# A change to a kernel

A Trainium2 kernel in Tile for eight cores. Each change is traced through the code before it is run; then its result is given, and at the end why.

## The inputs

From the reference program:

~~~python
D_MODEL = 2048
BATCH = 1
SEQ = 256
DEPTH = 1
PLE_DIM = 256
ATTN_HEADS = 8
ATTN_HEAD_DIM = 128
ATTN_BLOCK = 128
MLSTM_HEADS = 4
MLSTM_QK_DIM = 128
MLSTM_V_DIM = 256
MLSTM_CHUNK = 64
CONV_WIDTH = 4
ATTN_WIDTH = ATTN_HEADS * ATTN_HEAD_DIM
MLSTM_QK_WIDTH = MLSTM_HEADS * MLSTM_QK_DIM
MLSTM_WIDTH = MLSTM_HEADS * MLSTM_V_DIM
MIX_WIDTH = ATTN_WIDTH + MLSTM_WIDTH
D_FF = -(-8 * D_MODEL // (3 * 256)) * 256
IN_WIDTHS = (ATTN_WIDTH, ATTN_WIDTH, ATTN_WIDTH, ATTN_HEADS,
             MLSTM_QK_WIDTH, MLSTM_QK_WIDTH, MLSTM_WIDTH, MLSTM_HEADS, MLSTM_HEADS, MLSTM_WIDTH)
IN_COLS = sum(IN_WIDTHS)
EPS = 1e-6
kernel_name = 'fox_mlstm_parallel_hybrid_block'
_first_inputs = setup_float32
_narrow_inputs = setup_float32
~~~

The reference program's inputs, by name, type and shape, before any split over the cores:

~~~text
x: bfloat16 [1, 256, 2048]
p: bfloat16 [1, 1, 256, 256]
w_norm_mix: bfloat16 [1, 2048]
w_in: bfloat16 [1, 2048, 6160]
fox_f_bias: bfloat16 [1, 8]
q_norm_w: bfloat16 [1, 128]
k_norm_w: bfloat16 [1, 128]
mlstm_conv_w: bfloat16 [1, 4, 1024]
mlstm_conv_b: bfloat16 [1, 1024]
mlstm_i_bias: bfloat16 [1, 4]
mlstm_f_bias: bfloat16 [1, 4]
mlstm_out_norm_w: bfloat16 [1, 1024]
w_out: bfloat16 [1, 2048, 2048]
w_norm_ffn: bfloat16 [1, 2048]
w_ffn_gate: bfloat16 [1, 2048, 5632]
w_ffn_up: bfloat16 [1, 2048, 5632]
w_ffn_down: bfloat16 [1, 5632, 2048]
w_norm_ple: bfloat16 [1, 2048]
w_ple_gate: bfloat16 [1, 2048, 2048]
w_ple_proj: bfloat16 [1, 256, 2048]
w_ple_post_norm: bfloat16 [1, 2048]
~~~

## The kernel

This version passes the check below.

~~~python
import concourse.bass as bass
from concourse import mybir
from concourse.replica_groups import get_cc_xor_peer_info, get_hbm_peer
BF = mybir.dt.bfloat16
F32 = mybir.dt.float32
ALU = mybir.AluOpType
ACTF = mybir.ActivationFunctionType
AX = mybir.AxisListType
GROUPS = [list(range(8))]
EPS = 1e-6
QS = 128 ** -0.5
BIG = 1e30
D = 2048
NFF = 704
def input_shard_spec():
    c = ("core_a", "core_b", "hbm")
    q = ("hbm", "core_a", "core_b")
    pair = ("core_a", "core_b")
    return {
        "x": (None, None, "hbm"),
        "w_norm_mix": (None, "hbm"),
        "w_in": (None, "hbm", None),
        "fox_f_bias": (None, c),
        "mlstm_i_bias": (None, pair),
        "mlstm_f_bias": (None, pair),
        "mlstm_out_norm_w": (None, c),
        "w_out": (None, None, q),
        "w_norm_ffn": (None, q),
        "w_ffn_gate": (None, None, c),
        "w_ffn_up": (None, None, c),
        "w_ffn_down": (None, c, None),
        "w_norm_ple": (None, q),
        "w_ple_gate": (None, None, q),
        "w_ple_proj": (None, None, q),
        "w_ple_post_norm": (None, q),
    }
class InOrder:
    def __init__(self, tc, eng):
        self.tc, self.eng, self.last, self.on = tc, eng, None, True
    def __getattr__(self, name):
        fn = getattr(self.eng, name)
        def call(*a, **k):
            one = fn(*a, **k)
            ins = getattr(one, "ins", None)
            if ins is not None:
                if self.on and self.last is not None:
                    self.tc.add_manual_dep(ins, self.last, mybir.DependencyInfo(mybir.DependencyClass.NoSync,
                                                                                mybir.DependencyReason.DATA))
                self.last = ins.name
            return one
        return call
def kernel(tc, ins, outs):
    nc = tc.nc
    out = outs[0][0]
    V, A, PE, GP, SP = nc.vector, nc.scalar, nc.tensor, nc.gpsimd, nc.sync
    with tc.sbuf_pool(name="sb", bufs=1) as sb, tc.sbuf_pool(name="wk", bufs=2) as wk, tc.sbuf_pool(name="ov", bufs=1) as ov, \
            tc.psum_pool(name="ps", bufs=5) as ps, tc.psum_pool(name="pq", bufs=1) as pq, tc.psum_pool(name="pt", bufs=2) as pt:
        def T(name, shape, dt=F32):
            return sb.tile(shape, dt, name=name)
        def O(name, kb, shape, dt=F32):
            return ov.tile(shape, dt, name=name, offset=int(kb * 1024))
        def P(name, shape=(128, 512), dt=F32):
            return ps.tile(list(shape), dt, name=name, tag="acc")
        def PQ(name, shape=(128, 512), dt=F32):
            return pq.tile(list(shape), dt, name=name, tag="own")
        def PT(name, shape, dt=BF):
            return pt.tile(list(shape), dt, name=name, tag="tp")
        mm = PE.matmul
        tsl = [slice(0, 128), slice(128, 256)]
        rvg = T("rvg", [128, 8])
        rvq = [T(f"rvq{t}", [128, 2, 1, 128]) for t in range(2)]
        rvc = T("rvc", [128, 6, 128])
        rvm = [T("rvm0", [128, 2, 128])[:], rvc[:, 0:2, :]]
        rvv = [T("rvv0", [128, 3, 128])[:], rvc[:, 3:6, :]]
        rvo = [T("rvo0", [128, 1, 128])[:], rvc[:, 2:3, :]]
        m1 = [T(f"m1{h}", [128, 256], BF) for h in range(2)]
        e1 = [T(f"e1{h}", [128, 8, 256], BF) for h in range(2)]
        m2 = [T(f"m2{h}", [128, 258 + 4 * h], BF) for h in range(2)]
        e2 = [T(f"e2{h}", [128, 8, 258 + 4 * h], BF) for h in range(2)]
        m3 = [T(f"m3{h}", [128, 8, 256], BF) for h in range(2)]
        e3 = [e1[h][:, :, 0:256] for h in range(2)]
        m4 = [T(f"m4{h}", [128, 258 + 2 * h], BF) for h in range(2)]
        m5 = [T(f"m5{h}", [128, 256], BF) for h in range(2)]
        shared = [rvg[:]] + [r[:] for r in rvq + e1 + e2] + [rvm[0], rvv[0], rvo[0], rvc[:]]
        with tc.collective(replica_groups=GROUPS, shared_outs=shared, sems=24) as cc:
            body(tc, ins, out, T, O, P, PQ, PT, wk, cc, rvg, rvq, rvc, rvm, rvv, rvo, m1, e1, m2, e2, m3, e3, m4, m5)
def body(tc, ins, out, T, O, P, PQ, PT, wk, cc, rvg, rvq, rvc, rvm, rvv, rvo, m1, e1, m2, e2, m3, e3, m4, m5):
    nc = tc.nc
    GP, SP = nc.gpsimd, nc.sync
    V, A, PE = (InOrder(tc, e) for e in (nc.vector, nc.scalar, nc.tensor))
    mm = PE.matmul
    tsl = [slice(0, 128), slice(128, 256)]
    def swap(i, dst, src, ns=1500):
        for arm in tc.SwitchCoreId([mybir.EngineType.Pool]):
            pr = get_hbm_peer(arm.pa)
            cc.remote_dma(dst, src, remote_sem=cc.sems[i], pid=pr.peer_pid, routing_id=pr.peer_routing_id,
                          dma_engine_mask=pr.peer_dma_mask)
        cc.wait_inc(cc.sems[i], 16, acquire=[dst], expected_ns=ns)
    hist = []
    NOSYNC = mybir.DependencyInfo(mybir.DependencyClass.NoSync, mybir.DependencyReason.DATA)
    SYNC = mybir.DependencyInfo(mybir.DependencyClass.Sync, mybir.DependencyReason.DATA)
    def bulk(dst, src, after=None, depth=4):
        one = SP.dma_start(out=dst, in_=src)
        if hist:
            tc.add_manual_dep(one.ins, hist[-1], NOSYNC)
        if len(hist) >= depth:
            tc.add_manual_dep(one.ins, hist[-depth], SYNC)
        if after is not None:
            tc.add_manual_dep(one.ins, after, SYNC)
        hist.append(one.ins.name)
    warm = T("warm", [128, 128], BF)
    with tc.high_priority():
        V.memset(warm[:], 0.0)
    wu = P("wu")
    def warmup(n):
        for _ in range(n):
            mm(wu[:, 0:128], warm[:], warm[:], start=True, stop=True)
    xsrc = ins["x"][0].rearrange("(t p) d -> p t d", p=128)
    x = O("x", 24, [128, 2, 1024], BF)
    prm = T("prm", [8, 128], BF)
    bias = T("bias", [128, 3], BF)
    prm2 = T("prm2", [12, 128], BF)
    SP.dma_start(out=x[:, 0, :], in_=xsrc[:, 0, :])
    nc.scalar.dma_start(out=prm[:], in_=ins["w_norm_mix"][0].rearrange("(k p) -> k p", p=128))
    nc.scalar.dma_start(out=x[:, 1, :], in_=xsrc[:, 1, :])
    pid = SP.partition_id()
    j2 = pid // 2
    pidA = nc.scalar.partition_id()
    bA, oA = (pidA + 1) % 2, pidA % 2
    gcols = (pidA // 2) * 2 + bA, pidA // 2 + 12, pidA // 2 + 8, pidA
    pidV = nc.vector.partition_id()
    bV = (pidV + 1) % 2
    nc.scalar.preload_act_table_set("natural_log_exp_and_others")
    wsrc = ins["w_in"][0].rearrange("(k p) c -> p k c", p=128)
    wb = {}
    woff = {"aq": 0, "ak": 4, "mq": 8, "mk": 10, "mv": 12, "av": 16, "mo": 20}
    wg = T("wg", [128, 8, 16], BF)
    def load_in(nm, off, n, parts, **how):
        wb[nm] = O("w_" + nm, woff[nm], [128, 8, n], BF)
        m = 8 // parts
        for i in range(parts):
            bulk(wb[nm][:, i * m:(i + 1) * m, :], wsrc[:, i * m:(i + 1) * m, bass.ds(off, n)], **how)
    load_in("aq", j2 * 256, 256, 2)
    for i, goff in enumerate((3072, 5128)):
        SP.dma_start(out=wg[:, :, 8 * i:8 * i + 8], in_=wsrc[:, :, goff:goff + 8])
    load_in("ak", j2 * 256 + 1024, 256, 2)
    load_in("mq", j2 * 128 + 3080, 128, 2)
    load_in("mk", j2 * 128 + 3592, 128, 2)
    load_in("mv", j2 * 256 + 4104, 256, 2)
    load_in("av", j2 * 256 + 2048, 256, 2, depth=3)
    pin = T("pin", [128, 2, 256], BF)
    wpp = T("wpp", [128, 2, 256], BF)
    wo = T("wo", [128, 16, 256], BF)
    wosrc = ins["w_out"][0].rearrange("(k p) c -> p k c", p=128)
    rows = T("rows", [128, 3, 256], BF)
    gsrc = ins["w_ffn_gate"][0].rearrange("(k p) c -> p k c", p=128)
    usrc = ins["w_ffn_up"][0].rearrange("(k p) c -> p k c", p=128)
    wgu = []
    for c0, n in ((0, 384), (384, 320)):
        wgu.append(T(f"wgu{len(wgu)}", [128, 16, 2, n], BF))
    def load_gu(i, k):
        c0, n = ((0, 384), (384, 320))[i]
        dep = 4 if i == 0 else 3 if k < 4 else 6
        ks = slice(k, k + 2) if i else slice(k % 8 * 2 + k // 8, k % 8 * 2 + k // 8 + 3, 2)
        bulk(wgu[i][:, ks, 0, :], gsrc[:, ks, c0:c0 + n], depth=dep)
        bulk(wgu[i][:, ks, 1, :], usrc[:, ks, c0:c0 + n], depth=dep)
    def load_row(i, nm):
        bulk(rows[:, i, :], ins[nm][0:1, :].partition_broadcast(128), depth=4 if i == 0 else 7)
    ident = T("ident", [128, 128])
    with tc.high_priority():
        GP.memset(ident[:], 1.0)
        GP.affine_select(ident[:], ident[:], pattern=[[-1, 128]], compare_op=ALU.is_equal, fill=0.0, base=0,
                         channel_multiplier=1)
    identb = T("identb", [128, 128], BF)
    V.tensor_copy(identb[:], ident[:])
    ones = T("ones", [128, 128])
    V.memset(ones[:], 1.0)
    onesb = T("onesb", [128, 128], BF)
    V.memset(onesb[:], 1.0 / 128)
    onecb = T("onecb", [128, 1], BF)
    V.memset(onecb[:], 1.0)
    zrow = T("zrow", [128, 128])
    V.memset(zrow[:], 0.0)
    epsc = T("epsc", [128, 1])
    V.memset(epsc[:], EPS)
    nhalf = T("nhalf", [128, 8])
    V.memset(nhalf[:], -0.5)
    peer = T("peer", [128, 1])
    V.tensor_copy(peer[:], zrow[:, bass.ds(bV, 1)])
    pidG = GP.partition_id()
    hdG = (pidG // 2) * 128
    for s_ in range(2):
        GP.dma_start(out=prm2[2 + 4 * s_:6 + 4 * s_, :], in_=ins["mlstm_conv_w"][0][:, bass.ds(hdG + 512 * s_, 128)])
        GP.dma_start(out=prm2[10 + s_:11 + s_, :], in_=ins["mlstm_conv_b"][0:1, bass.ds(hdG + 512 * s_, 128)])
    GP.dma_start(out=prm2[0:1, :], in_=ins["q_norm_w"][0:1, :])
    GP.dma_start(out=prm2[1:2, :], in_=ins["k_norm_w"][0:1, :])
    maskp = T("maskp", [128, 128])
    GP.memset(maskp[:], 0.0)
    GP.affine_select(maskp[:], maskp[:], pattern=[[1, 128]], compare_op=ALU.is_ge, fill=BIG, base=0,
                     channel_multiplier=-1)
    maskb = T("maskb", [128, 128], BF)
    GP.memset(maskb[:], 0.0)
    GP.affine_select(maskb[:], maskb[:], pattern=[[-1, 128]], compare_op=ALU.is_ge, fill=-BIG, base=0,
                     channel_multiplier=1)
    up = T("up", [128, 2, 259], BF)
    GP.memset(up[:], 0.0)
    GP.dma_start(out=bias[:, 0:1], in_=ins["fox_f_bias"][0:1, 0:1].partition_broadcast(128))
    GP.dma_start(out=bias[:, 1:2], in_=ins["mlstm_f_bias"][0:1, 0:1].partition_broadcast(128))
    GP.dma_start(out=bias[:, 2:3], in_=ins["mlstm_i_bias"][0:1, 0:1].partition_broadcast(128))
    uext = T("uext", [128, 256], BF)
    nuext = T("nuext", [128, 256], BF)
    GP.memset(uext[:], 1.0)
    GP.affine_select(uext[:, 0:128], uext[:, 0:128], pattern=[[1, 128]], compare_op=ALU.is_ge, fill=0.0, base=0,
                     channel_multiplier=-1)
    onw = T("onw", [128, 128], BF)
    GP.dma_start(out=onw[:], in_=ins["mlstm_out_norm_w"][0:1, :].partition_broadcast(128))
    warmup(24)
    prp = PT("prp", [128, 33])
    PE.transpose(prp[:, 0:8], prm[0:8, :], identb[0:8, 0:8])
    wcol = T("wcol", [128, 8])
    V.tensor_copy(wcol[:], prp[:, 0:8])
    sg = T("sg", [128, 2, 4])
    ssx = sg[:, :, 3:4]
    for t in range(2):
        A.activation(m3[t][:, 0:4, :].rearrange("p a b -> p (a b)"), x[:, t, :], ACTF.Square, accum_out=sg[:, t, 3:4])
    xhi = O("xhi", 28, [128, 8, 256], BF)
    xlo = O("xlo", 32, [128, 8, 256], BF)
    xt = []
    for t in range(2):
        tp = PT("xt", [128, 8, 128])
        for k in range(8):
            PE.transpose(tp[:, k, :], x[:, t, k * 128:(k + 1) * 128], identb[:])
        if t == 0:
            warmup(4)
            for i in range(2):
                c = slice(4 * i, 4 * i + 4)
                V.tensor_tensor(xhi[:, c, tsl[0]], tp[:, c, :], wcol[:, c].rearrange("p (k o) -> p k o", o=1).to_broadcast([128, 4, 128]), ALU.mult)
        else:
            for k in range(8):
                A.activation(xhi[:, k, tsl[1]], tp[:, k, :], ACTF.Copy, scale=wcol[:, k:k + 1])
        for k in range(8):
            V.scalar_tensor_tensor(xlo[:, k, tsl[t]], tp[:, k, :], wcol[:, k:k + 1], xhi[:, k, tsl[t]], ALU.mult, ALU.subtract)
    xs = T("xs", [128, 2, 256], BF)
    wgs = T("wgs", [128, 8, 4], BF)
    for i, c_ in enumerate(gcols):
        A.copy(wgs[:, :, i:i + 1], wg[:, :, bass.ds(c_, 1)])
    A.copy(xs[:], x[:, :, bass.ds(pidA // 2 * 256, 256)])
    V.tensor_scalar(nuext[:], uext[:], -1.0, None, op0=ALU.mult)
    go = T("go", [128, 2, 1])
    def proj_gates():
        gp = P("gp")
        for xx in (xhi, xlo):
            if xx is xlo:
                yield
            for t in range(2):
                for k in range(8):
                    mm(gp[:, 4 * t:4 * t + 4], xx[:, k, tsl[t]], wgs[:, k, :], start=(t == 0 and xx is xhi and k == 0),
                       stop=(t == 1 and xx is xlo and k == 7))
        gpv = gp[:, 0:8].rearrange("p (t c) -> p t c", t=2)
        V.tensor_copy(sg[:, :, 0:3], gpv[:, :, 0:3])
        swap(0, rvg[:], sg[:].rearrange("p t c -> p (t c)"))
        V.tensor_copy(go[:], gpv[:, :, 3:4])
    scol = T("scol", [128, 2, 2])
    emsx, rstd = scol[:, 0, :], scol[:, 1, :]
    cb = [T(f"cb{t}", [128, 8, 128]) for t in range(2)]
    psq = {}
    psm, psp, psv, pso = ([c[:, a:b, :] for c in cb] for a, b in ((0, 2), (2, 3), (3, 7), (7, 8)))
    def proj_qk(t, i):
        nm = ("aq", "ak")[i]
        if i == 0:
            psq[t] = (P, PQ)[t]("p_qk", [128, 2, 2, 128])
        p_ = psq[t]
        for xx in (xhi, xlo):
            for h in range(2):
                for k in range(8):
                    mm(p_[:, i, h, :], wb[nm][:, k, h * 128:(h + 1) * 128], xx[:, k, tsl[t]],
                       start=(i == 0 and h == 0 and xx is xhi and k == 0), stop=(i == 1 and h == 1 and xx is xlo and k == 7))
                if i == 1 and h == 1 and xx is xlo:
                    s_ = wk.tile([128, 2, 1, 128], F32, name="sq_")
                    if t == 0:
                        A.copy(s_[:], p_[:, :, bass.ds(bA, 1), :])
                    else:
                        V.tensor_copy(s_[:], p_[:, :, bass.ds(bV, 1), :])
                    swap(1 + 4 * t, rvq[t][:], s_[:])
                    o_ = psq[t] = wk.tile([128, 2, 1, 128], F32, name="oq_")
                    A.copy(o_[:], p_[:, :, bass.ds(oA, 1), :])
                yield
    def proj_mqk(t):
        p_ = P("p_mqk", [128, 2, 128])
        for i, nm in enumerate(("mq", "mk")):
            for k in range(8):
                mm(p_[:, i, :], wb[nm][:, k, :], xhi[:, k, tsl[t]], start=(k == 0), stop=(k == 7))
            if i == 1:
                s_ = psm[t]
                A.copy(s_, p_[:])
                if t == 0:
                    swap(2, rvm[0], s_)
            yield
    def proj_v(t):
        p_ = P("p_v", [128, 2, 2, 128])
        for i, nm in enumerate(("mv", "av")):
            for k in range(8):
                mm(p_[:, i, :, :].rearrange("p h c -> p (h c)"), xhi[:, k, tsl[t]], wb[nm][:, k, :], start=(k == 0), stop=(k == 7))
                if k == 3:
                    yield
            if i == 1:
                b_ = psv[t].rearrange("p (a b o) c -> p a b o c", a=2, o=1)
                for n_, at in ((0, bA), (1, oA)):
                    A.activation(b_[:, n_], p_[:, :, bass.ds(at, 1), :], ACTF.Copy, scale=rstd[:, t:t + 1])
                if t == 0:
                    swap(3, rvv[0], psv[0][:, 0:3, :])
            yield
    def proj_o(t):
        p_ = P("p_o", [128, 2, 128])
        for k in range(8):
            mm(p_[:].rearrange("p h c -> p (h c)"), xhi[:, k, tsl[t]], wb["mo"][:, k, :], start=(k == 0), stop=(k == 7))
            if k == 3:
                yield
        A.copy(psp[t], p_[:, bass.ds(bA, 1), :])
        if t == 0:
            swap(4, rvo[0], psp[0])
        A.copy(pso[t], p_[:, bass.ds(oA, 1), :])
        yield
    pc = T("pc", [128, 12])
    wqs = T("wqs", [128, 1])
    hcb = T("hcb", [128, 2])
    dg = T("dg", [128, 8, 128], BF)
    def params():
        prp2 = PT("prp2", [128, 33])
        PE.transpose(prp2[:, 0:12], prm2[:], identb[0:12, 0:12])
        A.copy(pc[:], prp2[:, 0:12])
        V.tensor_scalar(wqs[:], pc[:, 0:1], QS, None, op0=ALU.mult)
        V.tensor_scalar(hcb[:], pc[:, 10:12], -1.0, None, op0=ALU.mult)
        for j in range(8):
            if j < 3:
                A.activation(dg[:, j, :], identb[:], ACTF.Copy, scale=pc[:, 2 + j:3 + j])
            else:
                V.tensor_scalar(dg[:, j, :], identb[:], pc[:, 2 + j:3 + j], None, op0=ALU.mult)
    msx = T("msx", [128, 2])
    nrstd = T("nrstd", [128, 2])
    gt = T("gt", [128, 2, 3])
    sh, sl_ = T("sh", [128, 2, 2], BF), T("sl_", [128, 2, 2], BF)
    gh, gl = T("gh", [128, 2, 3], BF), T("gl", [128, 2, 3], BF)
    def split(hi, lo, src):
        V.tensor_copy(hi, src)
        V.tensor_tensor(lo, src, hi, ALU.subtract)
    tmp = {}
    def gates():
        rv = rvg[:].rearrange("p (t c) -> p t c", t=2)
        V.tensor_tensor(msx[:].rearrange("p (t c) -> p t c", c=1), ssx, rv[:, :, 3:4], ALU.add)
        V.tensor_scalar(msx[:], msx[:], 1.0 / D, EPS, op0=ALU.mult, op1=ALU.add)
        lnx = T("lnx", [128, 2])
        A.activation(lnx[:], msx[:], ACTF.Ln)
        A.activation(rstd, lnx[:], ACTF.Exp, scale=-0.5)
        gs_ = tmp["gsum"] = T("gsum", [128, 2, 3])
        V.tensor_tensor(gs_[:, :, 0:1], go[:], rv[:, :, 0:1], ALU.add)
        V.tensor_tensor(gs_[:, :, 1:3], sg[:, :, 1:3], rv[:, :, 1:3], ALU.add)
        V.tensor_scalar(emsx, msx[:], EPS, None, op0=ALU.mult)
    def gates2():
        gs_ = tmp["gsum"]
        split(sh[:], sl_[:], scol[:])
        for t in range(2):
            V.scalar_tensor_tensor(gt[:, t, :], gs_[:, t, :], rstd[:, t:t + 1], bias[:], ALU.mult, ALU.add)
        V.tensor_scalar(nrstd[:], rstd, -1.0, None, op0=ALU.mult)
        gab = T("gab", [128, 2, 2])
        A.activation(gab[:], gt[:, :, 0:2], ACTF.Abs)
        gex = T("gex", [128, 2, 2])
        A.activation(gex[:], gab[:], ACTF.Exp, scale=-1.0)
        gln = T("gln", [128, 2, 2])
        A.activation(gln[:], gex[:], ACTF.Ln, bias=1.0)
        V.scalar_tensor_tensor(gt[:, :, 0:2], gt[:, :, 0:2], 0.0, gln[:], ALU.min, ALU.subtract)
        split(gh[:], gl[:], gt[:])
    def spread(dst, his, los, j, rhs, start, stop):
        for one in (his, los):
            mm(dst, bc(one[:, j[0], j[1]:j[1] + 1]), rhs, start=(start and one is his), stop=(stop and one is los))
    def bc(ap):
        return ap.to_broadcast([128, 128])
    rrow = T("rrow", [128, 128])
    acol = T("acol", [128, 2])
    mrow = T("mrow", [128, 256])
    enm = T("enm", [128, 256])
    enc = T("enc", [128, 2])
    wt = [T("wt0", [128, 1, 128]), T("wt1", [128, 2, 128])]
    def rowscale():
        rrp = tmp["rrp"] = P("rrp")
        for t in range(2):
            spread(rrp[:, tsl[t]], sh, sl_, (1, t), identb[:], True, True)
    ftot = T("ftot", [128, 3])
    def mgates(t):
        ap_ = P("arp")
        a, fr = ap_[:, 0:128], ap_[:, 128:256]
        spread(a, gh, gl, (t, 1), nuext[:, 0:128], True, False)
        spread(a, gh, gl, (t, 2), identb[:], False, True)
        spread(fr, gh, gl, (t, 1), uext[:, 0:128], True, True)
        for one in (gh, gl):
            mm(ap_[:, 256:257], uext[:, 0:128], one[:, t, 1:2], start=(one is gh), stop=(one is gl))
        V.tensor_tensor(acol[:, t:t + 1], gt[:, t, 2:3], ap_[:, 256:257], ALU.subtract)
        tmp["ar", t] = ap_
        mr = mrow[:, tsl[t]]
        if t == 0:
            V.tensor_tensor_scan(mr, a, zrow[:], 0.0, ALU.max, ALU.max)
        else:
            V.tensor_tensor_scan(mr, a, ftot[:, 0:1].to_broadcast([128, 128]), ftot[:, 1:2], ALU.max, ALU.max)
        V.tensor_tensor(wt[t][:, t, :], mr, maskp[:], ALU.add)
        V.tensor_tensor(enm[0:1, tsl[t]], fr[0:1, :], mr[0:1, :], ALU.add)
    def mtotal():
        V.tensor_copy(ftot[:, 0:1], tmp["ar", 0][:, 255:256])
        V.tensor_tensor(ftot[:, 1:2], ftot[:, 0:1], mrow[:, 127:128], ALU.add)
        V.tensor_tensor(ftot[:, 2:3], ftot[:, 0:1], acol[:, 0:1], ALU.add)
    def mgates2(t):
        mr = mrow[:, tsl[t]]
        ap_ = tmp["ar", t]
        A.activation(wt[t][:, t, :], wt[t][:, t, :], ACTF.Exp, scale=-1.0, bias=acol[:, t:t + 1])
        A.activation(enm[0:1, tsl[t]], enm[0:1, tsl[t]], ACTF.Exp, scale=-1.0)
        if t == 1:
            A.activation(wt[1][:, 0, :], mr, ACTF.Exp, scale=-1.0, bias=ftot[:, 2:3])
    def menm(t):
        ap_ = tmp["ar", t]
        mm(ap_[:, 260:261], enm[0:1, tsl[t]], ones[0:1, 0:1], start=True, stop=True)
        V.tensor_copy(enc[:, t:t + 1], ap_[:, 260:261])
    def f32(m, c):
        return m[..., c:c + 2].bitcast(F32)
    qk = T("qk", [128, 2, 256])
    def qkn1(t):
        qr = tmp["qr", t] = wk.tile([128, 2, 128], F32, name="qr")
        V.tensor_tensor(qr[:].rearrange("p i (o c) -> p i o c", o=1), psq[t][:], rvq[t][:], ALU.add)
        tmp["gate"] = V.last
        sq = wk.tile([128, 2, 128], BF, name="sq")
        A.activation(sq[:], qr[:], ACTF.Square)
        tmp["sq", t] = sq
    def qkn1b(t):
        sq = tmp["sq", t]
        qp = tmp["qp", t] = P("qp", [128, 2, 128])
        for i in range(2):
            spread(qp[:, i, :], sh, sl_, (0, t), identb[:], True, False)
            mm(qp[:, i, :], onesb[:], sq[:, i, :], start=False, stop=True)
    def qkn2(t):
        qr, qp = tmp["qr", t], tmp["qp", t]
        rq = wk.tile([128, 2, 128], F32, name="rq")
        A.activation(rq[:], qp[:], ACTF.Ln)
        A.activation(rq[:], rq[:], ACTF.Exp, scale=-0.5)
        yield
        for i in range(2):
            V.scalar_tensor_tensor(qk[:, i, tsl[t]], qr[:, i, :], wqs[:] if i == 0 else pc[:, 1:2], rq[:, i, :],
                                   ALU.mult, ALU.mult)
    vm = T("vm", [128, 2, 257], BF)
    V.memset(vm[:, :, 256:257], 1.0)
    va = T("va", [128, 2, 128], BF)
    def v_sum(t):
        b_ = psv[t]
        V.tensor_tensor(vm[:, t, 0:128], b_[:, 0, :], rvv[t][:, 2, :], ALU.add)
        V.tensor_tensor(vm[:, t, 128:256], b_[:, 2, :], rvv[t][:, 0, :], ALU.add)
        V.tensor_tensor(va[:, t, :], b_[:, 3, :], rvv[t][:, 1, :], ALU.add)
    atn = {}
    def lg1(t):
        n = 128 * (t + 1)
        lp = tmp["lp", t] = P("lp")
        spread(lp[:, 0:n], gh, gl, (0, 0), nuext[:, 0:n], True, False)
        if t == 1:
            spread(lp[:, 128:256], gh, gl, (1, 0), nuext[:, 0:128], False, False)
        mm(lp[:, t * 128:n], identb[:], maskb[:], start=False, stop=False)
        yield
        mm(lp[:, 0:n], qk[:, 0, tsl[t]], qk[:, 1, 0:n], start=False, stop=True)
    def lg2(t):
        n = 128 * (t + 1)
        lp = tmp["lp", t]
        nmx = wk.tile([128, 1], F32, name="nmx")
        V.tensor_reduce(nmx[:], lp[:, 0:n], axis=AX.X, op=ALU.max, negate=True)
        pr = wk.tile([128, 256], F32, name="pr")
        rs = wk.tile([128, 1], F32, name="rs")
        A.activation(pr[:, 0:n], lp[:, 0:n], ACTF.Exp, bias=nmx[:], accum_out=rs[:])
        tmp["pr", t] = pr, rs
    def lg3(t):
        n = 128 * (t + 1)
        pr, rs = tmp["pr", t]
        V.reciprocal(rs[:], rs[:])
        pb = wk.tile([128, 256], BF, name="pb")
        V.tensor_scalar(pb[:, 0:n], pr[:, 0:n], rs[:], None, op0=ALU.mult)
        atn[t] = pb
    def attn_pt(t):
        pb = atn[t]
        ptt = PT("ptt", [128, 2, 128])
        for s in range(t + 1):
            PE.transpose(ptt[:, s, :], pb[:, s * 128:(s + 1) * 128], identb[:])
        pbt = wk.tile([128, 2, 128], BF, name="pbt")
        V.tensor_copy(pbt[:, 0:t + 1, :], ptt[:, 0:t + 1, :])
        atn[t] = pbt
    def attn_pv(t):
        pbt = atn[t]
        op = P("op")
        for s in range(t + 1):
            mm(op[:, 0:128], va[:, s, :], pbt[:, s, :], start=(s == 0), stop=(s == t))
        yield
        A.copy(m1[t][:, 0:128], op[:, 0:128])
    mqk = T("mqk", [128, 2, 256], BF)
    st = [T("st0", [128, 1, 128], BF), T("st1", [128, 2, 128], BF)]
    def cv1(t):
        us = wk.tile([128, 2, 128], F32, name="us")
        V.tensor_tensor(us[:], psm[t], rvm[t], ALU.add)
        V.tensor_tensor(up[:, :, 3 + 128 * t:131 + 128 * t], us[:], (tmp["rrp"][:, 0:128] if t == 0 else rrow[:]).rearrange("p (o c) -> p o c", o=1).to_broadcast([128, 2, 128]), ALU.mult)
        if t == 0:
            V.tensor_copy(rrow[:], tmp["rrp"][:, 128:256])
    def cvz(t):
        zp = tmp["zp", t] = P("zp", [128, 2, 128])
        for i in range(2):
            for j in range(4):
                mm(zp[:, i, :], dg[:, 4 * i + j, :], up[:, i, j + 128 * t:j + 128 * t + 128], start=(j == 0), stop=(j == 3))
    def cv2(t):
        zp = tmp["zp", t]
        th = tmp["th", t] = wk.tile([128, 2, 128], F32, name="th")
        for i in range(2):
            A.activation(th[:, i, :], zp[:, i, :], ACTF.Exp, scale=-1.0, bias=hcb[:, i:i + 1])
        V.tensor_scalar(th[:], th[:], 1e18, None, op0=ALU.min)
        A.activation(th[:], th[:], ACTF.Ln, bias=1.0)
        A.activation(th[:], th[:], ACTF.Exp, scale=-1.0)
    def cv3(t):
        zp, th = tmp["zp", t], tmp["th", t]
        for i in range(2):
            V.scalar_tensor_tensor(mqk[:, i, tsl[t]], zp[:, i, :], pc[:, 10 + i:11 + i], th[:, i, :], ALU.add, ALU.mult)
    def scores(t):
        sp = P("sp", [128, 2, 128])
        for s in range(t + 1):
            mm(sp[:, s, :], mqk[:, 1, tsl[s]], mqk[:, 0, tsl[t]], start=True, stop=True)
        V.scalar_tensor_tensor(st[t][:], sp[:, 0:t + 1, :], QS, wt[t][:], ALU.mult, ALU.mult)
    def nd1(t):
        nd = tmp["nd", t] = P("nd")
        for s in range(t + 1):
            mm(nd[:, 0:257], st[t][:, s, :], vm[:, s, :], start=(s == 0), stop=(s == t))
    def nd2(t):
        nd = tmp["nd", t]
        hd = tmp["hd", t] = wk.tile([128, 8], F32, name="hd")
        hsq = wk.tile([128, 256], F32, name="hsq", tag="junk")
        V.tensor_scalar(hd[:, 0:1], nd[:, 256:257], -1.0, enc[:, t:t + 1], op0=ALU.mult, op1=ALU.max)
        V.tensor_tensor(hd[:, 1:2], nd[:, 256:257], hd[:, 0:1], ALU.max)
        V.scalar_tensor_tensor(hd[:, 2:3], hd[:, 1:2], EPS, hd[:, 1:2], ALU.mult, ALU.mult)
        A.activation(hsq[:], nd[:, 0:256], ACTF.Square, accum_out=hd[:, 3:4])
        A.activation(hd[:, 4:5], hd[:, 3:4], ACTF.Ln, scale=1.0 / 256, bias=hd[:, 2:3])
        A.activation(hd[:, 5:6], hd[:, 4:5], ACTF.Exp, scale=-0.5)
        tmp["exp", t] = A.last
    def nd3(t):
        nd, hd = tmp["nd", t], tmp["hd", t]
        g = tmp["g", t] = wk.tile([128, 128], BF, name="g")
        V.scalar_tensor_tensor(g[:], nd[:, 128:256], hd[:, 5:6], tmp["mog", t][:], ALU.mult, ALU.mult)
    def og1(t):
        mog = tmp["mog", t] = wk.tile([128, 128], F32, name="mog")
        V.tensor_tensor(mog[:].rearrange("p (o c) -> p o c", o=1), pso[t], rvo[t], ALU.add)
    def og2(t):
        mog = tmp["mog", t]
        A.activation(mog[:], mog[:], ACTF.Exp, scale=nrstd[:, t:t + 1])
    def og3(t):
        mog = tmp["mog", t]
        V.tensor_scalar(mog[:], mog[:], 1e18, None, op0=ALU.min)
        A.activation(mog[:], mog[:], ACTF.Ln, bias=1.0)
        A.activation(mog[:], mog[:], ACTF.Exp, scale=-1.0)
    def og4(t):
        mog = tmp["mog", t]
        V.tensor_tensor(mog[:], mog[:], onw[:], ALU.mult)
    def mout(t):
        gT = PT("gT", [128, 128])
        PE.transpose(gT[:], tmp["g", t][:], identb[:])
        V.tensor_copy(m1[t][:, 128:256], gT[:])
    er = T("er", [128, 2, 256])
    def ebranch():
        ptp = PT("ptp", [128, 2, 256])
        for t in range(2):
            for k in range(2):
                PE.transpose(ptp[:, k, tsl[t]], pin[:, t, k * 128:(k + 1) * 128], identb[:])
        pT = T("pT", [128, 2, 256], BF)
        A.copy(pT[:], ptp[:])
        yield
        for t in range(2):
            ep = P("ep")
            for k in range(2):
                mm(ep[:, 0:256], pT[:, k, tsl[t]], wpp[:, k, :], start=(k == 0), stop=(k == 1))
            A.copy(er[:, t, :], ep[:, 0:256])
            junk2 = wk.tile([128, 256], F32, name="junk2", tag="junk")
            A.activation(junk2[:], er[:, t, :], ACTF.Square, accum_out=f32(m2[1], 258 + 2 * t))
    def bcast(i, dst, src):
        raw = mybir.dt.uint16
        cc.remote_dma_broadcast_einops(dst.bitcast(raw), src.bitcast(raw), remote_sem=cc.sems[9 + i], repeat="R p f -> S p R f")
        cc.wait_inc(cc.sems[9 + i], 16, acquire=[dst])
    def a2a(i, dst, src):
        n_ = cc.remote_dma_broadcast_einops(dst, src[:], remote_sem=cc.sems[9 + i], rearrange="R p S f -> S p R f")
        cc.wait_inc(cc.sems[9 + i], n_, acquire=[dst])
    def kslot(e, k):
        kb = k // 2
        return e[:, (kb % 4) * 2 + kb // 4, (k % 2) * 128:(k % 2) * 128 + 128]
    def qblk(r):
        return (r % 2) * 4 + r // 2
    def stat(name, ap, cnt, n_, act_=False, after=None):
        r = T(name, [128, n_])
        V.tensor_scalar(r[:], ap, 1.0 / cnt, EPS, op0=ALU.mult, op1=ALU.add)
        if act_:
            A.activation(r[:], r[:], ACTF.Ln)
            A.activation(r[:], r[:], ACTF.Exp, scale=-0.5)
        else:
            one = GP.tensor_tensor(r[:], r[:], nhalf[:, 0:n_], ALU.pow)
            if after is not None:
                tc.add_manual_dep(one.ins, after.ins.name, NOSYNC)
        return r
    x2 = T("x2", [128, 2, 256])
    x2h = T("x2h", [128, 2, 256], BF)
    x2l = T("x2l", [128, 2, 256], BF)
    rb = T("rb", [128, 2, 128])
    def half_out(h):
        e = e1[h]
        for c in ((slice(0, 128), slice(128, 256)) if h == 0 else (slice(0, 256),)):
            pa = tmp["pa", h, c.start] = PQ("pa") if c.start == 0 else P("pa")
            mm(pa[:, c], identb[:], xs[:, h, c], start=True, stop=False)
            for b in range(2):
                for r in range(8):
                    mm(pa[:, c], e[:, r, tsl[b]], wo[:, 8 * b + r, c], start=False, stop=(b == 1 and r == 7))
                if b == 0:
                    yield
            yield
    def send_x2a():
        xw = tmp["xwa"] = wk.tile([128, 128], BF, name="xwa", bufs=1)
        V.tensor_tensor(xw[:], tmp["pa", 0, 0][:, 0:128], rows[:, 0, 0:128], ALU.mult)
        A.copy(x2[:, 0, 0:128], tmp["pa", 0, 0][:, 0:128])
        yield
        tp = PT("tp2", [128, 256])
        PE.transpose(tp[:, 0:128], xw[:], identb[:])
        V.tensor_copy(m2[0][:, 0:128], tp[:, 0:128])
        bcast(2, e2[0][:, :, 0:128], m2[0][:, 0:128])
    def send_x2b():
        xw = wk.tile([128, 128], BF, name="xwb", bufs=1)
        V.tensor_tensor(xw[:], tmp["pa", 0, 128][:, 128:256], rows[:, 0, 128:256], ALU.mult)
        A.copy(x2[:, 0, 128:256], tmp["pa", 0, 128][:, 128:256])
        junk3 = wk.tile([128, 256], F32, name="junk3", tag="junk")
        A.activation(junk3[:], x2[:, 0, :], ACTF.Square, accum_out=f32(m2[0], 256))
        yield
        tp = PT("tp2", [128, 256])
        PE.transpose(tp[:, 0:128], xw[:], identb[:])
        V.tensor_copy(m2[0][:, 128:256], tp[:, 0:128])
        bcast(13, e2[0][:, :, 128:258], m2[0][:, 128:258])
    def send_x2(h):
        pa = tmp["pa", h, 0]
        tail = send_norm(pa[:, 0:256], rows[:, 0, :], m2[h], True)
        yield
        tail()
        bcast(2 + h, e2[h][:], m2[h][:])
    def keep_x2(h):
        pa = tmp["pa", h, 0]
        A.copy(x2[:, h, :], pa[:, 0:256])
        V.tensor_copy(x2h[:, h, :], x2[:, h, :])
        V.tensor_tensor(x2l[:, h, :], x2[:, h, :], x2h[:, h, :], ALU.subtract)
    def send_norm(src, wrow, m, split=False):
        xw = wk.tile([128, 256], BF, name="xw")
        V.tensor_tensor(xw[:], src, wrow, ALU.mult)
        junk3 = wk.tile([128, 256], F32, name="junk3", tag="junk")
        A.activation(junk3[:], src, ACTF.Square, accum_out=f32(m, 256))
        def tail():
            tp = PT("tp2", [128, 256])
            for i in range(2):
                PE.transpose(tp[:, i * 128:(i + 1) * 128], xw[:, i * 128:(i + 1) * 128], identb[:])
            V.tensor_copy(m[:, 0:256], tp[:])
        if split:
            return tail
        tail()
    def rowstat(name, e, after=None):
        s = wk.tile([128, 1], F32, name="s_" + name)
        V.tensor_reduce(s[:], f32(e, 256), axis=AX.XY, op=ALU.add)
        return stat(name, s[:], D, 1, after=after)
    act = O("act", 24, [128, 2, 6, 128], BF)
    rh, rl = T("rh", [128, 2, 1], BF), T("rl", [128, 2, 1], BF)
    def gu_scale(h):
        r2 = rowstat(f"r2{h}", e2[h])
        split(rh[:, h, :], rl[:, h, :], r2[:])
    def gu_scale2(h):
        rp = P("rp")
        spread(rp[:, 0:128], rh, rl, (h, 0), identb[:], True, True)
        V.tensor_copy(rb[:, h, :], rp[:, 0:128])
    rs3 = T("rs3", [128, 3])
    def stats_b():
        V.tensor_reduce(rs3[:], e2[1][:, :, 256:262].bitcast(F32).rearrange("p r c -> p c r"), axis=AX.X, op=ALU.add)
        V.tensor_scalar(rs3[:, 0:1], rs3[:, 0:1], 1.0 / D, EPS, op0=ALU.mult, op1=ALU.add)
        V.tensor_scalar(rs3[:, 1:3], rs3[:, 1:3], 4.0 / D, 4.0 * EPS, op0=ALU.mult, op1=ALU.add)
        GP.tensor_tensor(rs3[:], rs3[:], nhalf[:, 0:3], ALU.pow)
    def stats_use():
        split(rh[:, 1, :], rl[:, 1, :], rs3[:, 0:1])
    def eweight(t):
        V.scalar_tensor_tensor(er[:, t, :], er[:, t, :], rs3[:, 1 + t:2 + t], rows[:, 2, :], ALU.mult, ALU.mult)
    EO = [*range(0, 16, 2), *range(1, 16, 2)]
    def gu_head(h):
        e = e2[h]
        EV, OD = EO[0:8], EO[8:16]
        units = [(j, i, ks) for j in range(3) for i in range(2) for ks in (EV, OD)]
        if h == 0:
            first = [u for u in units if u[1] == 0 and u[2] is EV]
            units = first + [u for u in units if u not in first]
        for j, i, ks in units:
            if ks is EV and i == 0:
                tmp["gu", j] = P("gu", [128, 2, 128])
            for k in ks:
                mm(tmp["gu", j][:, i, :], wgu[0][:, k, i, j * 128:(j + 1) * 128], kslot(e, k), start=(k == 0), stop=(k == 15))
            yield
    def gu_gs(h, j):
        gs = tmp["gs", j] = wk.tile([128, 2, 128], F32, name="gs", bufs=3)
        V.tensor_tensor(gs[:], tmp["gu", j][:], rb[:, h:h + 1, :].to_broadcast([128, 2, 128]), ALU.mult)
    def gu_silu(j):
        sl = tmp["sl", j] = wk.tile([128, 128], F32, name="sl")
        A.activation(sl[:], tmp["gs", j][:, 0, :], ACTF.Silu)
    def gu_act(h, j):
        V.tensor_tensor(act[:, h, j, :], tmp["sl", j][:], tmp["gs", j][:, 1, :], ALU.mult)
    def gu_last(h):
        e = e2[h]
        w = wgu[1][:].rearrange("p k i c -> p k (i c)")
        gs = wk.tile([128, 5, 128], F32, name="gs5", bufs=1)
        sl = wk.tile([128, 3, 128], F32, name="sl3", bufs=1)
        LO, HI = range(8), range(8, 16)
        units = [(i, ks) for i in range(5) for ks in (LO, HI)]
        units.insert(1, units.pop(4))
        gus = {}
        for n, (i, ks) in enumerate(units):
            i0, i1 = (0, 2) if i < 2 else (2, 5)
            if i0 not in gus:
                gus[i0] = P("gu", [128, i1 - i0, 128])
            gu = gus[i0]
            for k in ks:
                mm(gu[:, i - i0, :], w[:, k, i * 128:(i + 1) * 128], kslot(e, k), start=(k == 0), stop=(k == 15))
            yield
            if n != 4 and n != 9:
                continue
            V.tensor_tensor(gs[:, i0:i1, :], gu[:], rb[:, h:h + 1, :].to_broadcast([128, i1 - i0, 128]), ALU.mult)
            if i0 == 0:
                A.activation(sl[:, 0:2, :], gs[:, 0:2, :], ACTF.Silu)
            else:
                A.activation(sl[0:64, 2, :], gs[0:64, 2, :], ACTF.Silu)
        lo, hi = slice(0, 64), slice(64, 128)
        for n, (gp_, gi, up_, ui) in enumerate(((lo, 0, hi, 2), (hi, 0, lo, 3), (lo, 1, hi, 3), (hi, 1, lo, 4), (lo, 2, hi, 4))):
            V.tensor_tensor(act[gp_, h, 3 + n // 2, :], sl[gp_, gi, :], gs[up_, ui, :], ALU.mult)
    def gu_whole(h):
        yield from gu_head(h)
        yield from gu_last(h)
    def down(h, c):
        dp = P("dp")
        for j in range(6):
            kk = 128 if j < 5 else 64
            mm(dp[:], act[0:kk, h, j, :], wd[0:kk, j, c * 512:(c + 1) * 512], start=(j == 0), stop=(j == 5))
        b = c // 2
        j0 = 2 * (c % 2)
        dst = m3[h][:].rearrange("p (j b) f -> p b j f", b=2)[:, b, j0:j0 + 2, :]
        src = dp[:].rearrange("p (j f) -> p j f", j=2)
        if c % 2 == 0:
            A.copy(dst, src)
        else:
            V.tensor_copy(dst, src)
    def down_piece(p):
        blocks = ((0, 0, 4), (1, 0, 3), (1, 3, 4))
        dps = [P("dp") for _ in blocks]
        def part(i, js):
            b, s0, s1 = blocks[i]
            n = (s1 - s0) * 128
            for j in js:
                kk = 128 if j < 5 else 64
                src = wd[0:kk, j, b * 1024:(b + 1) * 1024].rearrange("q (s f) -> q s f", f=256)[:, s0:s1, p * 128:(p + 1) * 128]
                mm(dps[i][:, 0:n].rearrange("q (s f) -> q s f", f=128), act[0:kk, 1, j, :], src, start=(j == 0), stop=(j == 5))
        if p == 0:
            for i in range(3):
                part(i, range(3))
        for i, (b, s0, s1) in enumerate(blocks):
            part(i, range(3, 6) if p == 0 else range(6))
            n = (s1 - s0) * 128
            dp = dps[i]
            dst = m3[1][:].rearrange("p (j b) f -> p b j f", b=2)[:, b, s0:s1, p * 128:(p + 1) * 128]
            src = dp[:, 0:n].rearrange("q (s f) -> q s f", f=128)
            if i == 1:
                A.copy(dst, src)
            else:
                V.tensor_copy(dst, src)
        a2a((5, 10)[p], e3[1][:, :, p * 128:(p + 1) * 128], m3[1][:, :, p * 128:(p + 1) * 128])
    x3 = T("x3", [128, 2, 256])
    ss3 = T("ss3", [128, 2])
    def x3_piece(p):
        c = slice(p * 128, (p + 1) * 128)
        o = p * 130
        xp = P("xp")
        mm(xp[:, 0:128], identb[:], x2h[:, 1, c], start=True, stop=False)
        mm(xp[:, 0:128], identb[:], x2l[:, 1, c], start=False, stop=False)
        for r in range(8):
            mm(xp[:, 0:128], identb[:], e3[1][:, r, c], start=False, stop=(r == 7))
        xw = wk.tile([128, 128], BF, name="xw3")
        V.tensor_tensor(xw[:], xp[:, 0:128], rows[:, 1, c], ALU.mult)
        junk = wk.tile([128, 128], F32, name="junk4", tag="junk")
        A.activation(junk[:], xp[:, 0:128], ACTF.Square, accum_out=f32(m4[1], o + 128))
        yield
        tp = PT("tp3", [128, 128])
        PE.transpose(tp[:], xw[:], identb[:])
        V.tensor_copy(m4[1][:, o:o + 128], tp[:])
        bcast((7, 11)[p], e2[1][:, :, o:o + 130], m4[1][:, o:o + 130])
        A.copy(x3[:, 1, c], xp[:, 0:128])
    ple = {}
    def ple_piece(p):
        e = e2[1]
        o = p * 130
        if p == 0:
            ple[0], ple[1] = PQ("zp3"), P("zp3")
            V.tensor_reduce(ss3[:, 0:1], f32(e, 128), axis=AX.XY, op=ALU.add)
            V.tensor_scalar(ss3[:, 0:1], ss3[:, 0:1], 4.0 / D, 4.0 * EPS, op0=ALU.mult, op1=ALU.add)
        for c in range(2):
            for kb in range(8):
                r = (kb % 4) * 2 + kb // 4
                mm(ple[c][:, 0:128], e[:, r, o:o + 128], wpg[:, 2 * kb + p, c * 128:(c + 1) * 128],
                   start=(p == 0 and kb == 0), stop=(p == 1 and kb == 7))
    def ple_end():
        r3 = T("r31", [128, 1])
        V.tensor_reduce(ss3[:, 1:2], f32(e2[1], 258), axis=AX.XY, op=ALU.add)
        V.tensor_scalar(r3[:], ss3[:, 1:2], 4.0 / D, ss3[:, 0:1], op0=ALU.mult, op1=ALU.add)
        GP.tensor_tensor(r3[:], r3[:], nhalf[:, 0:1], ALU.pow)
        tg = wk.tile([128, 256], F32, name="tg")
        for p in range(2):
            c = slice(p * 128, (p + 1) * 128)
            A.activation(tg[:, c], ple[p][:, 0:128], ACTF.Tanh, scale=r3[:])
            V.tensor_tensor(tg[:, c], tg[:, c], er[:, 1, c], ALU.mult)
        for p in range(2):
            c = slice(p * 128, (p + 1) * 128)
            V.tensor_tensor(e1[1][:, 0, c], tg[:, c], x3[:, 1, c], ALU.add)
        send_out(1)
    def half_x3(h):
        V.tensor_reduce(x3[:, h, :], e3[h].rearrange("p r c -> p c r"), axis=AX.X, op=ALU.add)
        V.tensor_tensor(x3[:, h, :], x3[:, h, :], x2[:, h, :], ALU.add)
        tail = send_norm(x3[:, h, :], rows[:, 1, :], m4[h], True)
        yield
        tail()
        bcast(6 + h, e2[h][:, :, 0:258], m4[h][:])
    def half_ple(h):
        e = e2[h]
        zp = tmp["zp2"] = P("zp2")
        for k in range(16):
            mm(zp[:, 0:256], kslot(e, k), wpg[:, k, :], start=(k == 0), stop=(k == 15))
            yield
    def ple_scale(h):
        r3 = tmp["r3", h] = rowstat(f"r3{h}", e2[h])
        V.tensor_scalar(r3[:], r3[:], 0.5, None, op0=ALU.mult)
    def ple_tanh(h):
        tg = tmp["tg", h] = wk.tile([128, 256], F32, name="tg")
        A.activation(tg[:], tmp["zp2"][:, 0:256], ACTF.Tanh, scale=tmp["r3", h][:])
    def ple_out(h):
        tg = tmp["tg", h]
        V.scalar_tensor_tensor(tg[:], tg[:], 1.0, er[:, h, :], ALU.add, ALU.mult)
        V.tensor_tensor(e1[h][:, 0, :], tg[:], x3[:, h, :], ALU.add)
    def send_out(h):
        sem = cc.sems[17 + h]
        for arm in tc.SwitchCoreId([mybir.EngineType.Pool]):
            r = arm.logical % 8
            peers = [get_cc_xor_peer_info(arm.logical - r + i, i, node_id_4=arm.node_id_4) for i in range(8)]
            if r:
                cc.remote_dma(e1[h][:, r, :], e1[h][:, 0, :], remote_sem=sem, pid=peers[r].peer_pid,
                              routing_id=peers[r].peer_routing_id, dma_engine_mask=peers[r].peer_dma_mask)
            else:
                n = sum(bin(p.peer_dma_mask).count("1") for p in peers[1:])
                cc.wait_inc(sem, n, acquire=[e1[h][:, 1:8, :]], expected_ns=1500)
        for b in range(2):
            eng = SP if b == 0 or h == 0 else nc.scalar
            eng.dma_start(out=out[h * 128:(h + 1) * 128, b * 1024:(b + 1) * 1024].rearrange("p (j f) -> p j f", j=4),
                          in_=e1[h][:].rearrange("p (j b) f -> p b j f", b=2)[:, b, :, 0:256])
    def run(g):
        for _ in g:
            pass
    def second():
        for g in (proj_qk(1, 0), proj_qk(1, 1), proj_mqk(1), proj_v(1), proj_o(1)):
            yield from g
    rest = second()
    def fill(n):
        for _ in range(n):
            next(rest, None)
    V.on = A.on = False
    def step(g, n):
        for _ in range(n):
            next(g, None)
    gq, gg = proj_qk(0, 0), proj_gates()
    run(gq)
    step(gg, 1)
    gk = proj_qk(0, 1)
    step(gk, 2)
    V.on = A.on = True
    run(gg)
    params()
    run(gk)
    gates()
    run(proj_mqk(0))
    gates2()
    load_in("mo", j2 * 256 + 5136, 256, 2, depth=3)
    for i in range(4):
        bulk(wo[:, 4 * i:4 * i + 4, :], wosrc[:, 4 * i:4 * i + 4, :], depth=3)
    load_row(0, "w_norm_ffn")
    for k in range(0, 16, 2):
        load_gu(0, k)
    for k in range(0, 16, 2):
        load_gu(1, k)
    bulk(pin[:], ins["p"][0, 0].rearrange("(t p) d -> p t d", p=128), depth=7)
    bulk(wpp[:], ins["w_ple_proj"][0].rearrange("(k p) c -> p k c", p=128), depth=7)
    load_row(1, "w_norm_ple")
    load_row(2, "w_ple_post_norm")
    gv = proj_v(0)
    step(gv, 2)
    qkn1(0)
    fill(1)
    rowscale()
    cv1(0)
    run(gv)
    qkn1b(0)
    fill(1)
    cvz(0)
    run(qkn2(0))
    cv2(0)
    v_sum(0)
    mgates(0)
    go_ = proj_o(0)
    step(go_, 1)
    mgates2(0)
    cv3(0)
    run(go_)
    run(lg1(0))
    lg2(0)
    fill(2)
    scores(0)
    menm(0)
    og1(0)
    og2(0)
    og3(0)
    lg3(0)
    fill(1)
    nd1(0)
    nd2(0)
    fill(2)
    attn_pt(0)
    og4(0)
    fill(1)
    nd3(0)
    run(attn_pv(0))
    fill(3)
    mout(0)
    bcast(0, e1[0][:, :, 0:128], m1[0][:, 0:128])
    bcast(12, e1[0][:, :, 128:256], m1[0][:, 128:256])
    mtotal()
    mgates(1)
    qkn1(1)
    mgates2(1)
    fill(4)
    qkn1b(1)
    qn = qkn2(1)
    next(qn)
    ho = half_out(0)
    step(ho, 2)
    sx, sy = send_x2a(), send_x2b()
    next(sx)
    run(qn)
    step(ho, 1)
    run(sx)
    step(ho, 1)
    next(sy)
    menm(1)
    lg = lg1(1)
    next(lg)
    run(sy)
    run(lg)
    fill(9)
    swap(6, rvc[:], cb[1][:, 0:6, :])
    lg2(1)
    lg3(1)
    gA = gu_whole(0)
    step(gA, 3)
    attn_pt(1)
    gu_scale(0)
    step(gA, 2)
    cv1(1)
    v_sum(1)
    step(gA, 4)
    gu_scale2(0)
    cvz(1)
    gu_gs(0, 0)
    cv2(1)
    av = attn_pv(1)
    next(av)
    gu_gs(0, 1)
    step(gA, 4)
    cv3(1)
    og1(1)
    og2(1)
    scores(1)
    og3(1)
    run(av)
    bcast(1, e1[1][:, :, 0:128], m1[1][:, 0:128])
    gu_gs(0, 2)
    step(gA, 1)
    nd1(1)
    nd2(1)
    og4(1)
    one = A.preload_act_table_set("silu_and_others")
    tc.add_manual_dep(one.ins, tmp["exp", 1], NOSYNC)
    step(gA, 3)
    nd3(1)
    step(gA, 1)
    mout(1)
    for j in range(3):
        gu_silu(j)
        gu_act(0, j)
    V.on = A.on = False
    bcast(14, e1[1][:, :, 128:256], m1[1][:, 128:256])
    wd = O("wd", 0, [128, 6, D], BF)
    dsrc = ins["w_ffn_down"][0]
    for c in range(2):
        for i in range(6):
            kk = 128 if i < 5 else 64
            bulk(wd[0:kk, i, c * 1024:(c + 1) * 1024], dsrc[i * 128:i * 128 + kk, c * 1024:(c + 1) * 1024], depth=6)
    wpg = O("wpg", 28, [128, 16, 256], BF)
    pgsrc = ins["w_ple_gate"][0].rearrange("(k p) c -> p k c", p=128)
    for i in range(4):
        bulk(wpg[:, 4 * i:4 * i + 4, :], pgsrc[:, 4 * i:4 * i + 4, :], depth=1)
    eb = ebranch()
    next(eb)
    step(gA, 3)
    run(eb)
    run(gA)
    run(half_out(1))
    sx = send_x2(1)
    next(sx)
    down(0, 0)
    run(sx)
    keep_x2(1)
    V.on = True
    down(0, 1)
    down(0, 2)
    stats_b()
    down(0, 3)
    a2a(4, e3[0], m3[0])
    stats_use()
    gB = gu_whole(1)
    step(gB, 2)
    gu_scale2(1)
    eweight(0)
    eweight(1)
    step(gB, 2)
    gu_gs(1, 0)
    gu_silu(0)
    step(gB, 4)
    gu_act(1, 0)
    gu_gs(1, 1)
    gu_silu(1)
    gx = half_x3(0)
    next(gx)
    gu_act(1, 1)
    step(gB, 4)
    gu_gs(1, 2)
    gu_silu(2)
    step(gB, 3)
    gu_act(1, 2)
    run(gx)
    run(gB)
    ple_scale(0)
    zp2 = half_ple(0)
    down_piece(0)
    V.on = A.on = True
    down_piece(1)
    g0, g1 = x3_piece(0), x3_piece(1)
    next(g0)
    step(zp2, 4)
    run(g0)
    step(zp2, 4)
    next(g1)
    step(zp2, 4)
    run(g1)
    V.tensor_tensor(x3[:, 1, :], x3[:, 1, :], er[:, 1, :], ALU.add)
    run(zp2)
    ple_tanh(0)
    ple_out(0)
    send_out(0)
    ple_piece(0)
    wu = P("wu")
    for i in range(12):
        mm(wu[:, 0:128], identb[:], identb[:], start=True, stop=True)
    ple_piece(1)
    ple_end()
~~~

## The check

Each version is built for the chip and then run in the instruction-level simulator with its race detector on. The run must end, and the outputs must be finite and agree with the reference within bounds. A version can fail by a data race, a semaphore race, a deadlock, NaN or inf, wrong values, a read of memory that it has not written, or a refusal by the build. The simulator fills memory that was never written with NaN and refuses most reads of bytes that still belong to an earlier tile. Tile gives a tile its slot at its first write; tiles of one tag take their slots in the order in which the code first writes them, while other ready work may be reordered; a deadlock over slots is found when the kernel is built.

## Change 1, to the kernel above

~~~diff
--- before.py
+++ after.py
@@ -69,10 +69,11 @@
         tsl = [slice(0, 128), slice(128, 256)]
         rvg = T("rvg", [128, 8])
         rvq = [T(f"rvq{t}", [128, 2, 1, 128]) for t in range(2)]
-        rvc = T("rvc", [128, 6, 128])
-        rvm = [T("rvm0", [128, 2, 128])[:], rvc[:, 0:2, :]]
-        rvv = [T("rvv0", [128, 3, 128])[:], rvc[:, 3:6, :]]
-        rvo = [T("rvo0", [128, 1, 128])[:], rvc[:, 2:3, :]]
+        rvc = T("rvc", [128, 1024], BF)
+        rvx = rvc[:, 512:1024].rearrange("p (a c) -> p a c", c=128)
+        rvm = [T("rvm0", [128, 2, 128])[:], rvc[:, 0:512].bitcast(F32).rearrange("p (a c) -> p a c", c=128)]
+        rvv = [T("rvv0", [128, 3, 128], BF)[:], rvx[:, 1:4, :]]
+        rvo = [T("rvo0", [128, 1, 128], BF)[:], rvx[:, 0:1, :]]
         m1 = [T(f"m1{h}", [128, 256], BF) for h in range(2)]
         e1 = [T(f"e1{h}", [128, 8, 256], BF) for h in range(2)]
         m2 = [T(f"m2{h}", [128, 258 + 4 * h], BF) for h in range(2)]
@@ -262,9 +263,11 @@
         V.tensor_copy(go[:], gpv[:, :, 3:4])
     scol = T("scol", [128, 2, 2])
     emsx, rstd = scol[:, 0, :], scol[:, 1, :]
-    cb = [T(f"cb{t}", [128, 8, 128]) for t in range(2)]
+    cb = [T(f"cb{t}", [128, 1280], BF) for t in range(2)]
     psq = {}
-    psm, psp, psv, pso = ([c[:, a:b, :] for c in cb] for a, b in ((0, 2), (2, 3), (3, 7), (7, 8)))
+    psm = [c[:, 0:512].bitcast(F32).rearrange("p (a c) -> p a c", c=128) for c in cb]
+    cbx = [c[:, 512:1280].rearrange("p (a c) -> p a c", c=128) for c in cb]
+    psp, psv, pso = ([c[:, a:b, :] for c in cbx] for a, b in ((0, 1), (1, 5), (5, 6)))
     def proj_qk(t, i):
         nm = ("aq", "ak")[i]
         if i == 0:
@@ -956,7 +959,7 @@
     run(sy)
     run(lg)
     fill(9)
-    swap(6, rvc[:], cb[1][:, 0:6, :])
+    swap(6, rvc[:], cb[1][:, 0:1024])
     lg2(1)
     lg3(1)
     gA = gu_whole(0)
~~~

### Trace

1. The hunks, in the diff's order.
 - `rvc` goes from [128, 6, 128] F32 (3072 bytes per partition) to [128, 1024] BF (2048 bytes). `rvx` is a new view of elements 512 to 1024 as [128, 4, 128].
 - `rvm[1]` becomes an F32 view of elements 0 to 512. `rvv[1]` becomes `rvx[:, 1:4, :]` and `rvo[1]` becomes `rvx[:, 0:1, :]`. `rvv0` and `rvo0` become BF tiles.
 - `cb[t]` goes from [128, 8, 128] F32 to [128, 1280] BF. `psm` is an F32 view of 0 to 512. `psp`, `psv` and `pso` are BF blocks 0, 1 to 4 and 5 of `cbx`.
 - `swap(6, ...)` now sends `cb[1][:, 0:1024]` into `rvc[:]`. The semaphore index is unchanged, and no PSUM tag changes.

2. Does the packed message line up at the receiver?
 - Bytes 0 to 1023 of `cb[1]` are `psm[1]`, 256 F32 words. Bytes 0 to 1023 of `rvc` are `rvm[1]`.
 - `cbx` block 0 (bytes 1024 to 1279) is `psp[1]`. It lands in `rvx` block 0, which is `rvo[1]`.
 - `cbx` blocks 1, 2 and 3 are `psv[1]` blocks 0, 1 and 2. They land in `rvx` blocks 1 to 3, which are `rvv[1]`.
 - The source `0:1024` stops at byte 2048, before `psv` block 3 (2048 to 2303) and `pso` (2304 to 2559), both of which stay local. Source and destination are both 2048 bytes, so the layout agrees.

3. Do the t = 0 swaps agree in dtype and shape?
 - `swap(2, rvm[0], s_)` has F32 [128, 2, 128] on both sides.
 - `swap(3, rvv[0], psv[0][:, 0:3, :])` has BF [128, 3, 128] on both sides.
 - `swap(4, rvo[0], psp[0])` has BF [128, 1, 128] on both sides.
 - No cast arises. The three receive buffers are still in `shared`, as is `rvc[:]`.

4. Are the writers legal?
 - In `proj_v`, `psv[t].rearrange("p (a b o) c -> p a b o c", a=2, o=1)` splits 4 blocks as 2 x 2 x 1. Output `b_[:, n_]` is [128, 2, 1, 128], matching the PSUM slice `p_[:, :, bass.ds(at, 1), :]`.
 - The first activation (`bA`) fills blocks 0 and 1. The second (`oA`) fills blocks 2 and 3.
 - ScalarE reads F32 from PSUM and writes BF to SBUF. The Trainium skill's 4-byte write rule concerns PSUM destinations only.
 - `A.copy(s_, p_[:])` writes F32 through the bitcast view at byte 0 of `cb[t]`. The view starts at the tile's beginning and steps whole 4-byte elements.
 - `psp` and `pso` receive [128, 1, 128] each.

5. Are the readers legal, and do they read the right half?
 - `v_sum` adds `b_[:, 0, :]` to `rvv[t][:, 2, :]`, block 2 to 0, and block 3 to 1. These are the same indices as before, now BF plus BF into BF.
 - `og1` adds `pso[t]` and `rvo[t]`, both BF, into F32 `mog`.
 - `cv1` adds `psm[t]` and `rvm[t]`, both F32 [128, 2, 128].
 - All of these start at partition 0, so the different-quadrant hang condition does not apply.

6. Is every sent byte written before `swap(6, ...)`?
 - `rest` has these yields: `proj_qk` 4 in total, `proj_mqk` 2, `proj_v` 4, `proj_o` 2, which is 12.
 - The fills before the swap are 1+1+2+1+2+1+3+4 = 15, already past 12. So `psm[1]`, `psv[1]` and `psp[1]` are all traced before the swap.
 - Tile orders the swap after those writers through `cb[1]`. No unwritten byte is sent.

7. Is there a race on `rvc`?
 - Its one remote writer is swap 6, with `acquire=[dst]` on all of `rvc`. `cv1(1)`, `v_sum(1)` and `og1(1)` read afterwards.
 - The semaphore still rises by 16 from one remote DMA. The count comes from the engine mask, which is not altered.

8. Is the precision loss large?
 - The v partials are rounded to BF once, and `vm` and `va` were already BF after the sum. One extra rounding per half is of the same order.
 - The output-gate partials lose about 2^-9 relative before a sigmoid.
 - The convolution path, which goes through `psm`, stays F32, and so do q and k through `rvq`. Wrong values are not indicated.

9. What values does swap 6 carry in its declared dtype?
 - The old transfer was F32 to F32 over F32 data, every word finite.
 - The new one is `rvc[:]` from `cb[1][:, 0:1024]`, both BF. Its first 512 elements per partition are the halves of F32 words.
 - The upper half of each word is a truncated finite number. The lower half holds 16 low mantissa bits.
 - Read as BF, those bits are NaN or inf when bits 14 to 7 are all one.

10. Can that pattern occur?
 - `psm[1]` is a 1024-term FP32 sum of BF products with mixed exponents, copied in full F32, so its low mantissa bits are effectively spread.
 - There are 128 x 256 = 32768 words on each core. One in 256 low halves gives about 128 elements that look like NaN or inf. With random data this is practically certain on each core.

11. Does printed code treat this case specially?
 - `bcast` has `raw = mybir.dt.uint16` and sends `dst.bitcast(raw), src.bitcast(raw)`. Its messages `m2` and `m4` are BF tiles with F32 statistics placed by `f32(m, c)`, the same mixture.
 - `a2a` calls the same broadcast routine with BF operands and no bitcast, and `m3` holds only real BF values. `send_out` likewise sends true BF.
 - So the passing code masks the dtype in the function that carries F32 bits inside BF tiles, and leaves it in those that do not.
 - `swap` passes `dst` and `src` to `cc.remote_dma` as they are, with no raw view.

12. Would the bytes themselves be damaged?
 - A plain same-dtype DMA moves bytes, so on the chip `rvm[1]` would reread intact F32 words. The Trainium skill does not say that a copy alters NaN patterns.
 - The exposure is the check, which counts NaN or inf met on the way, in a simulator that marks unwritten memory with NaN. Whether it inspects a remote DMA's source by dtype is not in the printed lines. The uint16 view in `bcast` is the evidence that it does.

13. Space: `rvc` shrinks by 1024 bytes, `rvv0` by 768, `rvo0` by 256 and each `cb` by 1536. The `O` offsets are fixed and are not touched by the diff.

14. Weighing: layout, indices, ordering, legality and precision all hold. The one remaining fault is swap 6 carrying F32 words typed as BF without the raw view, so NaN-looking elements are present in the transfer. The forecast is NaN or inf on the way at that transfer. A pass remains possible if the transfer is an unchecked byte copy.

Verdict before the run: it produces NaN or inf (chance of passing: 40 in 100).

### Result

The version produced NaN or inf.

~~~text
concourse.bass_interp.WorkerFailure: Worker process crashed during simulation: 1 (exit code 1), 2 (exit code 1), 3 (exit code 1), 4 (exit code 1), 5 (exit code 1), 6 (exit code 1), 7 (exit code 1), 8 (exit code 1)
Worker 1 raised bass_rust.NonfiniteError: cb1_320 has 133 nan elements, 0.101470947265625%
(The other workers' errors are in this exception's `raised`, and on stderr.)
~~~

## Trying a fix

Steps 9 to 11 found this fault. `cb1_320` is the source of swap 6: 128 x 1024 elements, of which 133 is the printed 0.1015 %, near step 10's 128. The transfer needs the `uint16` view that `bcast` uses; swaps 2, 3 and 4 mix no dtypes.

~~~diff
--- before.py
+++ after.py
@@ -92,8 +92,9 @@
     mm = PE.matmul
     tsl = [slice(0, 128), slice(128, 256)]
-    def swap(i, dst, src, ns=1500):
+    def swap(i, dst, src, ns=1500, raw=None):
+        to, fr = (dst, src) if raw is None else (dst.bitcast(raw), src.bitcast(raw))
         for arm in tc.SwitchCoreId([mybir.EngineType.Pool]):
             pr = get_hbm_peer(arm.pa)
-            cc.remote_dma(dst, src, remote_sem=cc.sems[i], pid=pr.peer_pid, routing_id=pr.peer_routing_id,
+            cc.remote_dma(to, fr, remote_sem=cc.sems[i], pid=pr.peer_pid, routing_id=pr.peer_routing_id,
                           dma_engine_mask=pr.peer_dma_mask)
         cc.wait_inc(cc.sems[i], 16, acquire=[dst], expected_ns=ns)
@@ -960,5 +961,5 @@
     run(lg)
     fill(9)
-    swap(6, rvc[:], cb[1][:, 0:1024])
+    swap(6, rvc[:], cb[1][:, 0:1024], raw=mybir.dt.uint16)
     lg2(1)
     lg3(1)
~~~

Both sides of swap 6 become 1024 `uint16` elements per partition, so the same 2048 bytes move and no element reads as NaN. The count of 16 and `acquire=[dst]` stay as they were, and the readers' views are untouched. What the first fault may hide is the accuracy of the BF partials for v and the output gate, each rounded once more. That risk looks small beside the BF roundings already present. Chance of passing: 90 in 100.

The patched version passed the check.

The run confirms that the `uint16` view on both operands is enough for the build, the race detector and the output bounds; the patched version was not run on a chip. It only quiets the check: swap 6 sends the same 2048 bytes per partition as in change 1, with no order added and no part of the change given up. No printed line shows another place to mend.

## Why change 1 failed

The rule comes from the message and the patched run: the simulator tests the source slice of a remote DMA in the dtype under which it is sent, so a slice that mixes F32 words with BF elements can fail when it is sent under a BF view, and an integer view of both operands cures it. F32 words alone may go under an F32 view even from a BF tile, as swap 2 sends `psm[0]` in the patched version. Before the change swap 6 was F32 over true F32 words.

On a chip nothing would be harmed: the transfer copies bytes between operands of one dtype, and only the checker objects.

The trace in hindsight. Steps 9 to 11 decided it; the cause named is the real one.

Step 6 is false twice. "`proj_qk` 4 in total" should be 8, since each of the two calls yields for two `xx` and two `h`; `second()` therefore yields 8+2+4+2 = 16, not "12". "The fills before the swap are ... = 15" leaves out `fill(9)`; the total is 24. Fifteen steps would stop inside `proj_o(1)`, before `psp[1]` is written. The conclusion stands only because 24 exceeds 16.

Step 12 left open whether the source is inspected by dtype; the message confirms that it is. The pass of the patched version supports layout, ordering and precision as steps 2 to 8 closed them, in the simulator.

To carry over. When a change packs data of different dtypes into one tile and sends it by remote DMA, check the dtype under which the slice is sent, because the simulator tests the slice for NaN in that dtype. A fully written slice that mixes F32 words and BF elements is safe when both operands are viewed as an integer dtype; a fully written slice that holds finite values of one dtype only can be sent under a view of that dtype.
